# A change to a kernel

A Trainium2 kernel in Tile. Each change is traced through the code before it is run; then its result is given, and at the end why.

## The inputs

From the reference program:

~~~python
D_MODEL = 1024
BATCH = 1
SEQ = 256
DEPTH = 2
N_EVEN = (DEPTH + 1) // 2
N_ODD = DEPTH // 2
HEAD_DIM = 64
CONV_W = 3
A_W = D_MODEL // 2
B_W = D_MODEL - A_W
POOL_WINDOWS = (2, 4, 8, 16)
N_POOL = len(POOL_WINDOWS)
POOL_G = B_W // N_POOL
EV_IN_W = 3 * A_W + B_W
MIX_W = A_W + B_W
H_FOX = D_MODEL // (2 * HEAD_DIM)
H_MOBA = D_MODEL // (2 * HEAD_DIM)
H_ATT = H_FOX + H_MOBA
ATT_W = H_ATT * HEAD_DIM
OD_IN_W = 3 * ATT_W + H_FOX
ATTN_SCALE = HEAD_DIM ** -0.5
FOX_Q_BLOCK = 128
MOBA_BLOCK = 256
MOBA_TOPK = 3
MOBA_Q_CHUNK = 32
T5_BUCKETS = 32
T5_MAX_DIST = 128
FORGET_BIAS_INIT = 2.0
D_FF = 2816
RMS_EPS = 1e-6
GRID_W = 64
CTX_LEN = 256
N_MIXERS = 2
N_A = (DEPTH + 1) // 2
N_B = DEPTH // 2
MLA_HEADS = 8
QK_NOPE = 128
QK_ROPE = 64
V_DIM = 128
QK_DIM = QK_NOPE + QK_ROPE
Q_LORA = 384
KV_LORA = 256
ROPE_THETA = 10000.0
Q_BLOCK = 128
GM_CHUNK = 128
GM_GROUPS = 8
GM_HALF = 2 * D_MODEL
GM_GROUP_DIM = GM_HALF // GM_GROUPS
FFN_HIDDEN = 4 * D_MODEL
N_MOD = 6
def setup_inputs(seed=0):
    out = dict(first_inputs(seed))
    for name, value in second_inputs(seed + 1).items():
        if name != "x":
            out[name + "_2"] = value
    return out
def setup_inputs(seed=0):
    import zlib
    import numpy as np
    out = dict(_drawn_inputs(seed))
    spreads = {}
    factors = {'ffn_conv_b': 7.127,
     'ctx_2': 3.587,
     'norm_mix_g_2': 3.264,
     'mla_q_a_norm_2': 8.0,
     'mla_kv_a_norm_2': 8.0,
     'mla_q_norm_2': 8.0,
     'mla_k_norm_2': 8.0,
     'gm_ln_g_2': 5.544,
     'gm_ln_b_2': 24.295,
     'gm_bs_2': 5.722,
     'norm_ffn_g_2': 4.521}
    for name, (base, spread) in spreads.items():
        noise = np.random.default_rng([zlib.crc32(name.encode()), seed]).standard_normal(out[name].shape)
        drawn = base * np.exp(spread * noise) if base else spread * noise
        out[name] = jnp.asarray(drawn.astype(out[name].dtype))
    for name, factor in factors.items():
        out[name] = (out[name] * factor).astype(out[name].dtype)
    return out
~~~

## The kernel

This version passes the check below. Parts that the changes do not touch are left out, as marked.

~~~python
import math
from contextlib import ExitStack
import numpy as np
import concourse.bass as bass
import concourse.tile as tile
from concourse import mybir
from concourse._compat import with_exitstack
F32 = mybir.dt.float32
F32R = mybir.dt.float32r
AF = mybir.ActivationFunctionType
ALU = mybir.AluOpType
AX = mybir.AxisListType
P = 128
T = 256
D = 1024
KT = D // P
EPS = 1e-6
NFF = 22
BIG = 1e30
KEEP_LAST = 2
HOLD = 1
CTX_AT = 4
P_IN_W = 4
STATS_AT = (0, 1, 2, 0, 0, 0, 0, 0)
ROOT_AT = 4
POST_STATS_AT = (2, 4, 5)
U_AFTER = ((0, 1), (), (2, 3), (4, 5, 6, 7))
PLAN_POST, PLAN_MOD, PLAN_CTX = "ffff", "fffn", "faaa"
RESCALE_AT = (0, 0, 0, 0, 0, 0, 0, 1, 0, 1, 0, 2, 1, 2, 1)
OD_TAKE_Q = [0] * 7 + [1] * 4
OD_TAKE_PV = [0] * 8 + [1, 0, 0]
OD_TAKE_S = [0] * 8 + [1, 1, 0]
GM_TAKE = [0, 0] + [2] * 6
ADA_OD = [1, 1, 0, 1, 1, 2, 2, 1, 0, 0, 1]
ADA_MLA = [1, 0, 0, 0, 0, 0, 1, 1, 0]
ADA_GMV = [3, 3, 4, 3]
ADA_GM = [1, 1, 2, 1, 1, 0, 0, 0]
NPIECE = 394
EV_COL = {"b": 0, "c": 512, "v": 1024, "p": 1536}
def _lay_in(w, c0):
    return w[:, c0 : c0 + P].reshape(-1, P, P).transpose(1, 0, 2).reshape(P, -1)
def _lay_out(w, k):
    return w[k * P : (k + 1) * P, :]
def _lay_tm(w, kp, c0, n):
    return w[2 * kp * P : (2 * kp + 2) * P, c0 : c0 + n].reshape(2, P, n).transpose(1, 0, 2).reshape(P, 2 * n)
def _piece(i, label):
    kind, *a = label
    if kind == "ev_in":
        return _lay_in(i["ev_w_in"][0], EV_COL[a[0]] + a[1] * P)
    if kind == "ev_pool":
        return i["ev_pool_w"][0].transpose(1, 0, 2).reshape(P, 4 * P)
    if kind == "ev_out":
        return _lay_out(i["ev_w_out"][0], a[0])
    if kind == "ffn_in":
        return _lay_in(i["ffn_w_in"][a[0]], a[1] * NFF * P + a[2] * P)
    if kind == "ffn_out":
        return _lay_out(i["ffn_w_out"][a[0]], a[1])
    if kind == "od_v":
        return _lay_tm(i["od_w_in"][0], a[1], 2048 + a[0] * 512, 512)
    if kind == "od_in":
        return _lay_in(i["od_w_in"][0], a[0] * 1024 + a[1] * P)
    if kind == "od_f":
        w = np.zeros((P, 8, P), np.float32)
        w[:, :, :8] = i["od_w_in"][0][:, 3072:].reshape(8, P, 8).transpose(1, 0, 2)
        return w.reshape(P, 1024)
    if kind == "od_out":
        return _lay_out(i["od_w_out"][0], a[0])
    if kind == "kv_a":
        return _lay_in(i["mla_wkv_a_2"][0], a[0] * P)
    if kind == "kv_pe":
        w = np.zeros((P, 8, P), np.float32)
        w[:, :, :64] = i["mla_wkv_a_2"][0][:, 256:320].reshape(8, P, 64).transpose(1, 0, 2)
        return w.reshape(P, 1024)
    if kind == "q_a":
        return _lay_in(i["mla_wq_a_2"][0], a[0] * P)
    if kind == "q_pe":
        w = i["mla_wq_b_2"][0].reshape(3, P, 8, 192)[:, :, 4 * a[0] : 4 * a[0] + 4, 128:]
        return w.reshape(3, P, 2, P).transpose(1, 2, 0, 3).reshape(P, 768)
    if kind == "q_n":
        w = i["mla_wq_b_2"][0].reshape(3, P, 8, 192)[:, :, 2 * a[0] : 2 * a[0] + 2, :128]
        return w.transpose(1, 2, 0, 3).reshape(P, 768)
    if kind == "kv_b":
        w = i["mla_wkv_b_2"][0].reshape(2, P, 8, 256)[:, :, 2 * a[0] : 2 * a[0] + 2]
        return w.transpose(1, 2, 0, 3).reshape(P, 1024)
    if kind == "wo":
        return _lay_out(i["mla_wo_2"][0], a[0])
    if kind == "w1":
        return _lay_in(i["ffn_w1_2"][a[0]], a[1] * P)
    if kind == "w2":
        return _lay_out(i["ffn_w2_2"][a[0]], a[1])
    if kind == "gm_v":
        return _lay_tm(i["gm_w_in_2"][0], a[1], 2048 + a[0] * 512, 512)
    if kind == "gm_u":
        return _lay_in(i["gm_w_in_2"][0], a[0] * P)
    if kind == "gm_ws":
        return i["gm_ws_2"][0].transpose(2, 0, 1).reshape(P, 1024)
    if kind == "gm_out":
        return _lay_out(i["gm_w_out_2"][0], a[0])
    raise KeyError(kind)
_VEC = [
    ("mixg", 16), ("ffng", 16), ("fing", 8), ("evcw", 12), ("evps", 4), ("fcw", 132), ("fcb", 44),
# ... lines 102 to 104 left out
VOFF = {}
# ... lines 106 to 109 left out
NVEC = _o
# ... lines 111 to 128 left out
PERM = np.concatenate([np.arange(16, 32), np.arange(0, 16), np.arange(48, 64), np.arange(32, 48)])
SIGN = np.concatenate([-np.ones(16), np.ones(16), -np.ones(16), np.ones(16)])
def _rows(i):
    pe = i["mla_k_norm_2"][0, 128:]
    row = np.concatenate([pe, pe[PERM]])
    return np.broadcast_to(row[None], (P, row.size))
NROW = 64 + 64
_CONST = [
# ... lines 137 to 139 left out
COFF = {}
# ... lines 141 to 144 left out
NCONST = _o
NHELD = COFF["maskp"]
# ... lines 147 to 166 left out
    sel = np.zeros((P, 6), f)
# ... lines 168 to 189 left out
def kernel_body(ctx, tc, wst, ada, xin, cin, vec, rows, con, hot, relb, crows, bsin, out, labels):
    nc = tc.nc
    sb = ctx.enter_context(tc.tile_pool(name="sb", bufs=1))
    pp = ctx.enter_context(tc.tile_pool(name="pp", bufs=8, space=bass.MemoryType.PSUM))
    dp = ctx.enter_context(tc.tile_pool(name="dp", bufs=1, space=bass.MemoryType.DRAM))
    BUFS = {"raw": 4, "wh": 4, "wl": 4, "ada": 2, "f1": 5, "f2": 7, "r2": 8, "yq": 8, "b4": 11, "rb": 3, "s": 32}
    def tl(shape, tag, dt=F32, name=None):
        return sb.tile(shape, dt, tag=tag, name=f"{tag}_{len(labels)}_", bufs=BUFS[tag])
    def keep(shape, name, dt=F32):
        return sb.tile(shape, dt, tag=name, name=name, bufs=1)
    def bank(shape=(P, 512)):
        return pp.tile(list(shape), F32, tag="ps", name="ps")
    ACT, V, PE = nc.scalar, nc.vector, nc.tensor
    def small(n):
        return tl([P, n], "s")
    def rawf(ap):
        return ap.bitcast(F32)
    mark = [None]
    hold = [None, 0]
    def split(hi, lo, src):
        ACT.activation(hi, src, AF.Copy)
        V.tensor_sub(lo, src, rawf(hi))
        mark[0] = nc.cur_bb.bb.instructions[-1]
    def mm3(o, lh, ll, rh, rl, start, stop):
        PE.matmul(o, lh, rh, start=start, stop=False, skip_group_check=True)
        PE.matmul(o, lh, rl, start=False, stop=False, skip_group_check=True)
        PE.matmul(o, ll, rh, start=False, stop=stop, skip_group_check=True)
    class Weights:
        raw = None
        early = {}
        def ahead(self, labs, tag=None):
            for lab in labs:
                t = (None, None) if tag is None else (tl([P, 1024], tag, F32R), tl([P, 1024], tag, F32R))
                self.early[lab] = self.next(lab, 1024, *t)
        def next(self, label, n=1024, hi=None, lo=None):
            if label in self.early:
                return self.early.pop(label)
            i = len(labels)
            labels.append(label)
            if i % 2 == 0:
                self.raw = tl([P, 2048], "raw")
                nc.sync.dma_start(self.raw, wst[i // 2])
            src = self.raw[:, (i % 2) * 1024 : (i % 2) * 1024 + n]
            if hi is None:
                hi, lo = tl([P, n], "wh", F32R), tl([P, n], "wl", F32R)
            if isinstance(hi, list):
                for i, t in enumerate(hi):
                    split(t[:, 0, :], t[:, 1, :], src[:, i * 512 : (i + 1) * 512])
            elif hold[1] > 0:
                hold[1] -= 1
                with tc.issue_after(hold[0]):
                    split(hi, lo, src)
            else:
                split(hi, lo, src)
            return hi, lo
    W = Weights()
# ... lines 246 to 253 left out
    def vcol(name, j=0, n=1):
        o = VOFF[name] + j
        return vc[:, o : o + n]
    def cst(name):
        o = COFF[name]
        return cs[:, o : o + dict(_CONST)[name]]
    def table(name, n, tag):
        t = tl([P, n], tag)
        nc.sync.dma_start(t, con[:, COFF[name] : COFF[name] + n])
        return t
    ident, rot, sel, icnt = cst("ident"), cst("rot"), cst("sel"), cst("icnt")
    mhalf = keep([P, 16], "mhalf")
    V.memset(mhalf, -0.5)
# ... lines 267 to 269 left out
    def rsqrt(dst, src, scale, n):
        V.tensor_scalar(dst, src, scale, EPS, op0=ALU.mult, op1=ALU.add)
        nc.gpsimd.tensor_tensor(dst, dst, mhalf[:, :n], op=ALU.pow)
    def colstat(ps, sq, first, last, w=None):
        for b in range(2):
            PE.matmul(ps[:, 2 * b : 2 * b + 2], sq[:, b * P : (b + 1) * P], ones2 if w is None else w,
                      start=first and b == 0, stop=last, skip_group_check=True)
    def fold(sq, prev=None):
        nc.gpsimd.tensor_tensor(sq[:, 0, :], sq[:, 0, :], sq[:, 1, :], op=ALU.add)
        if prev is not None:
            nc.gpsimd.tensor_tensor(sq[:, 0, :], sq[:, 0, :], prev[:, 0, :], op=ALU.add)
    def note(x, q, sq, plan):
        if plan[q] == "a":
            fold(sq, x.late.pop()[0])
        elif plan[q] == "f":
            fold(sq)
        x.late.append((sq, 1 if plan[q] in "fa" else 2, 2 * q))
        x.fed = q
    def stats(x, w=None):
        if x.late:
            sq, n, m = x.late.pop(0)
            for e in range(n):
                colstat(x.ps, sq[:, e, :], x.n == 0, not x.late and x.fed == 3 and e == n - 1, w and w[:, m + e, :])
                x.n += 1
    def stat2(ps, i=0):
        return ps[:, 0:4].rearrange("p (b two) -> p b two", two=2)[:, :, i]
    def row_bcast(r, copy=True):
        ps = bank()
        for b in range(2):
            PE.matmul(ps[:, b * P : (b + 1) * P], r[:, b : b + 1].to_broadcast([P, P]), ident, start=True, stop=True)
        if not copy:
            return ps[:, :T]
        rb = tl([P, T], "rb")
        V.tensor_copy(rb, ps[:, :T])
        return rb
    def xtiles(full=False):
        t = keep([P, KT, T + 2], "xh", F32R), keep([P, KT, T + 2], "xl", F32R)
        return t if full else tuple(a[:, :, :T] for a in t)
    class PostNorm:
        def __init__(self, g, early=False):
            self.g, self.ps, self.n, self.early, self.late = g, None, 0, early, []
            self.plan = "fffn" if early else PLAN_POST
        def feed(self, q):
            if self.ps is None:
                self.ps = bank()
                self.xh, self.xl = xtiles()
            sq = tl([P, 2, T], "f2")
            ACT.activation(sq, h[:, 2 * q : 2 * q + 2, :], AF.Square)
            for e in range(2):
                m = 2 * q + e
                g = self.g[:, m : m + 1]
                if self.early:
                    V.tensor_scalar_mul(self.xh[:, m, :], h[:, m, :], g)
                else:
                    ACT.activation(self.xh[:, m, :], h[:, m, :], AF.Copy, scale=g)
                V.scalar_tensor_tensor(self.xl[:, m, :], h[:, m, :], g, rawf(self.xh[:, m, :]), op0=ALU.mult, op1=ALU.subtract)
            note(self, q, sq, self.plan)
        def stats(self):
            stats(self)
        def finish(self):
            while self.late:
                stats(self)
            self.r = small(2)
            rsqrt(self.r, stat2(self.ps), 1.0 / D, 2)
            self.rb = row_bcast(self.r)
    class ModNorm:
        def __init__(self, src, gs, sh, dst=None, pre=None):
            self.src, self.gs, self.sh, self.dst, self.pre = src, gs, sh, dst, pre
            self.ps, self.n, self.late, self.cols = None, 0, [], None
            self.plan = "nnnn" if pre is not None else PLAN_CTX if dst else PLAN_MOD
        def feed(self, q):
            if self.ps is None:
                self.ps = bank()
                self.gain = self.gs()
                if self.pre is not None:
                    self.cols = keep([P, KT, 2], "cols")
                    V.memset(self.cols, 1.0)
                    V.tensor_mul(self.cols[:, :, 1], self.pre, self.pre)
                    V.tensor_scalar_add(self.cols[:, :, 1], self.cols[:, :, 1], EPS)
                    g2 = small(8)
                    V.tensor_mul(g2, self.gain, self.pre)
                    self.gain = g2
                if self.dst is None:
                    self.uh, self.ul = xtiles(True)
                    self.xh, self.xl = self.uh[:, :, :T], self.ul[:, :, :T]
                    sh = self.sh.unsqueeze(2).to_broadcast([P, KT, 2])
                    split(self.uh[:, :, T:], self.ul[:, :, T:], sh)
                else:
                    self.xh, self.xl = self.dst
            sq = tl([P, 2, T], "f2")
            for e in range(2):
                ACT.activation(sq[:, e, :], self.src(2 * q + e), AF.Square)
            self.mark = nc.cur_bb.bb.instructions[-1]
            note(self, q, sq, self.plan)
            if self.dst is None:
                for m in U_AFTER[q]:
                    g = self.gain[:, m : m + 1]
                    ACT.activation(self.xh[:, m, :], self.src(m), AF.Copy, scale=g)
                    V.scalar_tensor_tensor(self.xl[:, m, :], self.src(m), g, rawf(self.xh[:, m, :]), op0=ALU.mult, op1=ALU.subtract)
        def stats(self):
            stats(self, self.cols)
        def root(self):
            while self.late:
                stats(self, self.cols)
            self.r = r = small(2)
            if self.pre is None:
                rsqrt(r, stat2(self.ps), 1.0 / D, 2)
            else:
                V.tensor_scalar(r, stat2(self.ps, 1), 1.0 / D, EPS * EPS, op0=ALU.mult, op1=ALU.add)
                nc.gpsimd.tensor_tensor(r, r, mhalf[:, :2], op=ALU.pow)
        def finish(self):
            self.rb = row_bcast(self.r, copy=False)
        def high(self, q):
            t = tl([P, 2, T], "f2")
            for e in range(2):
                m = 2 * q + e
                V.scalar_tensor_tensor(t[:, e, :], self.src(m), self.gain[:, m : m + 1], self.rb, op0=ALU.mult, op1=ALU.mult)
                ACT.activation(self.xh[:, m, :], t[:, e, :], AF.Identity, bias=self.sh[:, m : m + 1])
            return t
        def low(self, q, t):
            for e in range(2):
                m = 2 * q + e
                V.scalar_tensor_tensor(self.xl[:, m, :], t[:, e, :], self.sh[:, m : m + 1], rawf(self.xh[:, m, :]), op0=ALU.add, op1=ALU.subtract)
        def split(self):
            t = [self.high(q) for q in range(4)]
            hold[:] = nc.cur_bb.bb.instructions[-1], HOLD
            for q in range(4):
                self.low(q, t[q])
    def raw_pair(w, x, ahead=(), fill=None):
        pb = [bank(), bank()]
        for k in range(KT):
# ... lines 401 to 408 left out
            if k == ROOT_AT:
                x.root()
                x.finish()
        late = fill() if fill else ()
        rb = tl([P, T], "rb")
        ACT.activation(rb, x.rb, AF.Copy)
        x.split()
        for f in late:
            f()
        y, c = tl([P, 2, T], "f2"), small(2)
        for m in range(2):
            V.tensor_copy(c[:, m : m + 1], pb[m][:, T : T + 1])
            V.tensor_mul(y[:, m, :], pb[m][:, :T], rb)
        return y, c
    def in_pair(la, lb, x, w=None, hook=None, lo_last=False):
        ps = bank([P, 2, T])
        if w:
            for k in range(KT):
                if hook and k in POST_STATS_AT:
                    hook()
                s = slice(k * P, (k + 1) * P)
                for m in range(2):
                    if lo_last:
                        PE.matmul(ps[:, m, :], w[m][0][:, s], x.xh[:, k, :], start=k == 0 and m == 0, stop=False, skip_group_check=True)
                        PE.matmul(ps[:, m, :], w[m][1][:, s], x.xh[:, k, :], start=False, stop=False, skip_group_check=True)
                    else:
                        mm3(ps[:, m, :], w[m][0][:, s], w[m][1][:, s], x.xh[:, k, :], x.xl[:, k, :], k == 0 and m == 0, k == KT - 1)
            if lo_last:
                for k in range(KT):
                    s = slice(k * P, (k + 1) * P)
                    for m in range(2):
                        PE.matmul(ps[:, m, :], w[m][0][:, s], x.xl[:, k, :], start=False, stop=k == KT - 1, skip_group_check=True)
        else:
            for m, lab in enumerate((la, lb)):
                wh, wl = W.next(lab)
                for k in range(KT):
                    s = slice(k * P, (k + 1) * P)
                    mm3(ps[:, m, :], wh[:, s], wl[:, s], x.xh[:, k, :], x.xl[:, k, :], k == 0, k == KT - 1)
        return ps
    def tm_block(lab, c, x, w=(), hook=None):
        pb = [bank(), bank()]
        for kp in range(4):
            wh, wl = w[kp] if kp < len(w) else W.next((lab, c, kp))
            if hook and kp >= 1:
                hook()
            for b in range(2):
# ... lines 455 to 460 left out
    class Out:
        def __init__(self, label, ntiles, done, nxt=None):
            self.label, self.left, self.keep_last, self.done, self.nxt = label, ntiles, KEEP_LAST, done, nxt
            self.queue, self.acc, self.first = [], None, True
        def push(self, hi, lo, idx):
            self.queue.append((hi, lo, idx))
        def take(self, n=1):
            for _ in range(n):
                if self.queue and self.left > self.keep_last:
                    self._one()
        def _one(self):
            hi, lo, idx = self.queue.pop(0)
            if self.acc is None:
                self.acc = [bank([P, 2, T]) for _ in range(4)]
            wh, wl = W.next((*self.label, idx))
            for m in range(KT):
                s = slice(m * P, (m + 1) * P)
                mm3(self.acc[m // 2][:, m % 2, :], wh[:, s], wl[:, s], hi, lo, self.first and m % 2 == 0, False)
            self.first = False
            self.left -= 1
        def finish(self, ahead=(), more=()):
            W.ahead(more, "b4")
            while self.left > self.keep_last:
                self._one()
            w = [(W.next((*self.label, idx)), hi, lo) for hi, lo, idx in self.queue]
            ahead = [W.next(lab) for lab in ahead]
            for q in range(4):
                for m in (2 * q, 2 * q + 1):
                    s = slice(m * P, (m + 1) * P)
                    for i, ((wh, wl), hi, lo) in enumerate(w):
                        mm3(self.acc[q][:, m % 2, :], wh[:, s], wl[:, s], hi, lo, False, i == len(w) - 1)
                if self.nxt is not None and q == 3:
                    self.nxt.stats()
                self.done(q, self.acc[q])
                if self.nxt is not None:
                    self.nxt.feed(q)
            return ahead
    mod = [keep([P, 48], "mod0"), keep([P, 48], "mod1")]
    modc = keep([P, 16], "modc")
    def ada_steps():
        junk, ccrow = tl([P, 1024], "b4"), tl([P, 1024], "b4")
        nc.sync.dma_start(crow, crows[0].partition_broadcast(P))
        nc.sync.dma_start(ccrow, crows[1].partition_broadcast(P))
        ACT.activation(crow, crow, AF.Silu)
        ACT.activation(ccrow, ccrow, AF.Silu)
        for l in range(2):
            for c in range(48):
                raw = tl([P, 1024], "ada")
                nc.sync.dma_start(raw, ada[l, c])
                if l == 0 and c < 16:
                    V.tensor_tensor_reduce(junk, raw, ccrow, 1.0, 0.0, ALU.mult, ALU.add, modc[:, c : c + 1])
                    yield
                V.tensor_tensor_reduce(raw, raw, crow, 1.0, 0.0, ALU.mult, ALU.add, mod[l][:, c : c + 1])
                if c % 8 == 7:
                    g = slice(c - 7, c + 1)
                    b = vcol("adab", l * 48 + c - 7, 8)
                    if l == 0 and c < 16:
                        V.tensor_add(modc[:, g], modc[:, g], b)
                    V.tensor_add(mod[l][:, g], mod[l][:, g], b)
# ... lines 520 to 522 left out
    def ada_step(n=1):
        for _ in range(max(0, n)):
            if ada_n[0] < 112:
                with tc.issue_after(mark[0]):
                    next(ada_it)
                ada_n[0] += 1
    def mvec(t, s):
        return t[:, s * 8 : s * 8 + 8]
    def gain(g, t, s):
        def make():
            o = small(8)
            V.scalar_tensor_tensor(o, mvec(t, s), 1.0, g, op0=ALU.add, op1=ALU.mult)
            return o
        return make
    toep = []
    def make_toeplitz():
        ht = tl([32, 384], "f2")
        nc.sync.dma_start(ht, hot[:32])
        nc.sync.dma_start(rl, relb)
        nc.sync.dma_start(rw, rows)
        ps = bank()
        PE.matmul(ps[:8, :384], rl, ht, start=True, stop=True)
        mk = tl([8, 384], "f2")
        nc.sync.dma_start(mk, hot[32:40])
        tv = tl([8, 384], "f2")
        V.tensor_add(tv, ps[:8, :384], mk)
        scr = dp.tile([8, 512], F32, name="scr_t5")
        nc.sync.dma_start(scr[:, :384], tv)
        for i in range(2):
            t = tl([P, 4, T], "b4")
            src = bass.AP(tensor=scr.tensor, offset=scr.offset + i * 4 * 512, ap=[[1, P], [512, 4], [1, T]])
            nc.sync.dma_start(t, src)
            toep.append(t)
    def conv3(dst, src, w, bias=None):
        if bias is None:
            ACT.activation(dst, src, AF.Copy, scale=w[2])
        else:
            ACT.activation(dst, src, AF.Identity, scale=w[2], bias=bias)
        V.scalar_tensor_tensor(dst[:, 1:], src[:, : T - 1], w[1], dst[:, 1:], op0=ALU.mult, op1=ALU.add)
        V.scalar_tensor_tensor(dst[:, 2:], src[:, : T - 2], w[0], dst[:, 2:], op0=ALU.mult, op1=ALU.add)
    n0 = PostNorm(vcol("mixg", 0, 8), early=True)
    labels += [("ev_in", "c", 0), ("ev_in", "v", 0)]
    raw0 = tl([P, 2, 1024], "raw")
    w_first = [(tl([P, 1024], "wh", F32R), tl([P, 1024], "wl", F32R)) for _ in range(2)]
    for q in range(4):
        s = slice(2 * q * P, (2 * q + 2) * P)
        if q > 0:
            nc.sync.dma_start(h[:, 2 * q : 2 * q + 2, :], xin[:, 2 * q : 2 * q + 2, :])
        nc.sync.dma_start(raw0[:, :, s], wst[0].rearrange("p (m c) -> p m c", m=2)[:, :, s])
        for m in range(2):
            split(w_first[m][0][:, s], w_first[m][1][:, s], raw0[:, m, s])
        n0.feed(q)
    ps_first = in_pair(None, None, n0, w=w_first)
    ps_second = in_pair(("ev_in", "b", 0), ("ev_in", "p", 0), n0)
    nc.sync.dma_start(cs, con[:, :NHELD])
    for _ in range(4):
        n0.stats()
    ps_third = in_pair(("ev_in", "c", 1), ("ev_in", "v", 1), n0)
    n0.finish()
    ev_ahead = {("c", 0): ps_first, ("b", 0): ps_second, ("c", 1): ps_third}
    def ev_pair(a, b, j):
        return ev_ahead[a, j] if (a, j) in ev_ahead else in_pair(("ev_in", a, j), ("ev_in", b, j), n0)
    def resid(q, ps):
        V.tensor_add(h[:, 2 * q : 2 * q + 2, :], ps, h[:, 2 * q : 2 * q + 2, :])
    n1 = PostNorm(vcol("ffng", 0, 8))
    o = Out(("ev_out",), 8, resid, n1)
    pad = [tl([P, 16 + T], "f2") for _ in range(3)]
    for t in pad:
        V.memset(t[:, :16], 0.0)
    pwh, pwl = tl([P, 512], "b4", F32R), tl([P, 512], "b4", F32R)
    def ev_pool(j, pr):
        ps = bank()
        g = slice(j * P, (j + 1) * P)
        mm3(ps[:, :T], pwh[:, g], pwl[:, g], pr[:, 0, :], pr[:, 1, :], True, True)
        yr = tl([P, 2, T], "yq", F32R)
        sc = vcol("evps", j)
        ACT.activation(yr[:, 0, :], ps[:, :T], AF.Copy, scale=sc)
        V.scalar_tensor_tensor(yr[:, 1, :], ps[:, :T], sc, rawf(yr[:, 0, :]), op0=ALU.mult, op1=ALU.subtract)
        return yr
    rb2 = tl([P, T], "rb")
    V.tensor_mul(rb2, n0.rb, n0.rb)
    pools, late = [], []
    for j in range(4):
        ps = ev_pair("c", "v", j)
# ... lines 607 to 619 left out
        V.tensor_mul(y, y, cn)
        yr = tl([P, 2, T], "yq", F32R)
        split(yr[:, 0, :], yr[:, 1, :], y)
        o.push(yr[:, 0, :], yr[:, 1, :], j)
# ... lines 624 to 634 left out
        split(pr2[:, 0, :], pr2[:, 1, :], pv)
        late.append(pr2)
        if j > 0:
            pools.append(ev_pool(j - 1, late[j - 1]))
    o.take(2)
    pools.append(ev_pool(3, late[3]))
    for j in range(4):
        o.push(pools[j][:, 0, :], pools[j][:, 1, :], 4 + j)
    ahead = o.finish([("ffn_in", 0, 0, 0), ("ffn_in", 0, 1, 0)])
    def conv_ffn(l, x, nxt, each, first, after=(), more=()):
        o = Out(("ffn_out", l), NFF, resid, nxt)
        for j in range(NFF):
            if j == 0:
                ps = in_pair(None, None, x, first, x.stats)
                x.finish()
            else:
                ps = in_pair(("ffn_in", l, 0, j), ("ffn_in", l, 1, j), x)
            t = tl([P, 2, T], "f2")
            V.tensor_mul(t, ps, x.rb.unsqueeze(1).to_broadcast([P, 2, T]))
            a = tl([P, T], "f1")
            conv3(a, t[:, 0, :], [vcol("fcw", (l * 3 + i) * NFF + j) for i in range(3)], vcol("fcb", l * NFF + j))
            ACT.activation(a, a, AF.Silu)
            V.tensor_mul(a, a, t[:, 1, :])
            yr = tl([P, 2, T], "yq", F32R)
            split(yr[:, 0, :], yr[:, 1, :], a)
            o.push(yr[:, 0, :], yr[:, 1, :], j)
# ... lines 661 to 665 left out
    def each0(j):
        ada_step()
        if j == 10:
            make_toeplitz()
# ... lines 670 to 674 left out
    def od_v(c, w=(), hook=None):
        pb = tm_block("od_v", c, n2, w, hook)
        if hook:
            n2.finish()
        s = slice(c * 512, (c + 1) * 512)
        for b in range(2):
            ACT.activation(vh[b][:, s], pb[b], AF.Copy, scale=n2.r[:, b : b + 1])
            V.scalar_tensor_tensor(vl[b][:, s], pb[b], n2.r[:, b : b + 1], rawf(vh[b][:, s]), op0=ALU.mult, op1=ALU.subtract)
# ... lines 683 to 702 left out
    scr = dp.tile([8, T], F32, name="scr_f")
# ... lines 704 to 716 left out
    def od_bias(i):
        t = tl([P, 2, 384], "b4")
        for e in range(2):
            hd = 2 * i + e
            fr = frow[hd // 4][:, hd % 4, :]
            V.scalar_tensor_tensor(t[:, e, 0:P], fr[:, 0:P], fcol[:, hd : hd + 1], maskp[:, 0:P], op0=ALU.subtract, op1=ALU.add)
            V.scalar_tensor_tensor(t[:, e, P:], fr, fcol[:, 8 + hd : 9 + hd], maskp[:, P:], op0=ALU.subtract, op1=ALU.add)
        nbs.append(t)
    qk, att, aps, pts = {}, {}, {}, {}
    def half_in(ps, e, lab):
        wh, wl = W.next(lab)
        for k in range(KT):
            c = slice(k * P, (k + 1) * P)
            mm3(ps[:, e, :], wh[:, c], wl[:, c], n2.xh[:, k, :], n2.xl[:, k, :], k == 0, k == KT - 1)
    def od_q(m):
        aps[m] = bank([P, 2, T])
        half_in(aps[m], 0, ("od_in", 0, m))
    def od_k(m):
        ps = aps.pop(m)
        half_in(ps, 1, ("od_in", 1, m))
        t = tl([P, 2, T], "f2")
        V.tensor_mul(t, ps, rbx)
        th, tlo = tl([P, 2, T], "r2", F32R), tl([P, 2, T], "r2", F32R)
        ACT.activation(th, t, AF.Copy)
        nc.gpsimd.tensor_tensor(tlo, t, rawf(th), op=ALU.subtract)
        qk[m] = (th, tlo)
    def od_S(m):
        th, tlo = qk.pop(m)
        for e in range(2):
# ... lines 746 to 752 left out
            L = tl([P, 384], "f2")
# ... lines 754 to 769 left out
    def od_T(m):
        pa, pb = bank([P, 2, T]), bank([P, 2, P])
        for e in range(2):
            L = att.pop(2 * m + e)
            for i in range(2):
                PE.transpose(pa[:, e, i * P : (i + 1) * P], L[:, i * P : (i + 1) * P], ident)
            PE.transpose(pb[:, e, :], L[:, T:], ident)
        ah, al, b = [tl([P, 2, T], "r2", F32R) for _ in range(3)]
        split(ah, al, pa)
        b = b.rearrange("p i (e t) -> p i e t", e=2)
        split(b[:, 0], b[:, 1], pb)
        pts[m] = ah, al, b
    def od_PV(m):
        ps = bank([P, 2, T])
        c = slice(m * P, (m + 1) * P)
        ah, al, b = pts.pop(m)
        mm3(ps, vh[0][:, c], vl[0][:, c], ah, al, True, False)
        mm3(ps[:, :, P:], vh[1][:, c], vl[1][:, c], b[:, 0], b[:, 1], False, True)
        yr = tl([P, 2, T], "yq", F32R)
        for e in range(2):
            r = slice(64 * e, 64 * e + 64)
            split(yr[r, 0, :], yr[r, 1, :], ps[r, e, :])
        o.push(yr[:, 0, :], yr[:, 1, :], m)
# ... lines 793 to 814 left out
    def kv_latent(x, half, w=None):
        if w is None:
            ps = in_pair(("kv_a", 0), ("kv_a", 1), x)
        else:
            ps, c = raw_pair(w, x, [("q_a", 1), ("q_a", 2)])
            for m in range(2):
                V.tensor_scalar_add(ps[:, m, :], ps[:, m, :], c[:, m : m + 1])
        sq = tl([P, 2, T], "f2")
        ACT.activation(sq, ps, AF.Square)
        yield
        if w is None:
            wh, wl = W.next(("kv_pe",))
            pp_ = bank()
            for k in range(KT):
                c = slice(k * P, (k + 1) * P)
                mm3(pp_[:, :T], wh[:, c], wl[:, c], x.xh[:, k, :], x.xl[:, k, :], k == 0, k == KT - 1)
        else:
            pair = in_pair(None, None, x, [W.next(("kv_pe",)), W.next(("q_a", 0))], lo_last=True)
            pp_ = pair[:, 0, :]
            cx["q_a"] = pair[:, 1, :]
        pf = tl([64, T], "f1")
        V.tensor_copy(pf, pp_[:64, :T])
        yield
        st = bank()
        fold(sq)
        colstat(st, sq[:, 0, :], True, True)
        t = slice(half * T, (half + 1) * T)
        r = small(2)
        rsqrt(r, stat2(st), 1.0 / 256, 2)
        yield
        rb = row_bcast(r)
        cn = tl([P, 2, T], "f2")
        for j in range(2):
            V.scalar_tensor_tensor(cn[:, j, :], ps[:, j, :], vcol("kvan", j), rb, op0=ALU.mult, op1=ALU.mult)
        split(ckh[:, :, t], ckl[:, :, t], cn)
        ps = bank()
        for b in range(2):
            PE.transpose(ps[:, b * 64 : b * 64 + 64], pf[:, b * P : (b + 1) * P], ident[:64, :64])
        pe = tl([P, 2, 64], "f1")
        V.tensor_copy(pe, ps[:, 0:P].rearrange("p (b f) -> p b f", f=64))
        sq = tl([P, 2, 64], "f1")
        for b in range(2):
            ACT.activation(sq[:, b, :], pe[:, b, :], AF.Square, accum_out=sspe[:, 2 * half + b : 2 * half + b + 1])
        gk = rw[:, 0:64].unsqueeze(1).to_broadcast([P, 2, 64])
        dst = kpe[:, 2 * half : 2 * half + 2, :]
        V.tensor_mul(dst, pe, gk)
        if half == 1:
            cs_t = table("cost", 256, "f1").rearrange("p (i b f) -> p i b f", i=2, f=64)
            V.tensor_mul(dst, dst, cs_t[:, 0])
            gp = rw[:, 64:128].unsqueeze(1).to_broadcast([P, 2, 64])
            sg = tl([P, 2, 64], "f1")
            V.tensor_mul(sg, cs_t[:, 1], gp)
            rt = tl([P, 2, 64], "f1")
            for q in range(4):
                V.tensor_copy(rt[:, :, 16 * q : 16 * q + 16], pe[:, :, 16 * (q ^ 1) : 16 * (q ^ 1) + 16])
            V.tensor_mul(rt, rt, sg)
            V.tensor_add(dst, dst, rt)
# ... lines 872 to 883 left out
                def __init__(self, a):
                    self.a = a
                def __getitem__(self, key):
                    p, k, t = key
                    return self.a[k // 4][p, k % 4, t]
# ... lines 889 to 908 left out
    def gated(gm):
        def done(q, ps):
            for m in (2 * q, 2 * q + 1):
                V.scalar_tensor_tensor(h[:, m, :], ps[:, m % 2, :], gm[:, m : m + 1], h[:, m, :], op0=ALU.mult, op1=ALU.add)
        return done
    kvw, kvs, kvt, kpt, sm = {0: cx["kv_b"]}, {}, {}, {}, {}
    def kv_mm(hd, tp):
        a, e = hd // 2, hd % 2
        if a not in kvw:
            kvw[a] = W.next(("kv_b", a))
        if tp == 0:
            kvs[hd] = (tl([P, 2, 4, P], "b4", F32R), tl([P, 4, P], "f2"), small(4))
        wh, wl = kvw[a]
        vt, kf, ss = kvs[hd]
        junk = tl([P, 2, P], "f1")
        ps = bank([P, 2, T])
        for i in range(2):
            tb = 2 * tp + i
            t = slice(tb * P, (tb + 1) * P)
            for k in range(2):
                c = slice((2 * e + k) * T, (2 * e + k + 1) * T)
                mm3(ps[:, i, :], ckh[:, k, t], ckl[:, k, t], wh[:, c], wl[:, c], k == 0, k == 1)
        tt = slice(2 * tp, 2 * tp + 2)
        ACT.activation(kf[:, tt, :], ps[:, :, 0:P], AF.Copy)
        for i in range(2):
            tb = 2 * tp + i
            ACT.activation(junk[:, i, :], kf[:, tb, :], AF.Square, accum_out=ss[:, tb : tb + 1])
        split(vt[:, 0, tt, :], vt[:, 1, tt, :], ps[:, :, P:])
    cqh, cql = tl([P, 3, T], "b4", F32R), tl([P, 3, T], "b4", F32R)
    qa_sq, qst = [], []
    def q_a(j):
        if j == 0:
            ps = cx["q_a"]
        else:
            ps = bank()
            wh, wl = W.next(("q_a", j))
            for k in range(KT):
                s = slice(k * P, (k + 1) * P)
                mm3(ps[:, :T], wh[:, s], wl[:, s], m0.xh[:, k, :], m0.xl[:, k, :], k == 0, k == KT - 1)
        sq = tl([P, T], "f1")
        ACT.activation(sq, ps[:, :T], AF.Square)
        qa_sq.append(sq)
        g = vcol("qan", j)
        ACT.activation(cqh[:, j, :], ps[:, :T], AF.Copy, scale=g)
        V.scalar_tensor_tensor(cql[:, j, :], ps[:, :T], g, rawf(cqh[:, j, :]), op0=ALU.mult, op1=ALU.subtract)
    def q_a_stat(j):
        if j == 0:
            qst.append(bank())
        colstat(qst[0], qa_sq[j], j == 0, j == 2)
    lat1 = kv_latent(m0, 1, first)
    next(lat1)
    r1 = small(2)
    rsqrt(r1, stat2(m0.ps), 1.0 / D, 2)
    kv_mm(0, 0)
    kv_mm(1, 0)
    next(lat1)
    q_a(0)
    q_a(1)
    next(lat1)
    rb1 = row_bcast(r1)
    q_a_stat(0)
    next(lat1, None)
    q_a(2)
    q_a_stat(1)
    kv_mm(0, 1)
    q_a_stat(2)
    rc = small(2)
    rsqrt(rc, stat2(qst[0]), 1.0 / 384, 2)
    rc2 = small(2)
    V.scalar_tensor_tensor(rc2, rc, 1.0 / 192, rc, op0=ALU.mult, op1=ALU.mult)
    rcs = small(2)
    V.tensor_scalar_mul(rcs, rc, 192.0 ** -0.5)
    kv_mm(1, 1)
    n4 = ModNorm(lat, gain(vcol("nfg", 0, 8), mod[0], 4), mvec(mod[0], 3))
    o = Out(("wo",), 8, gated(mvec(mod[0], 2)), n4)
    qnh, qnl = xtiles()
    qph, qpl = tl([P, 4, T], "b4", F32R), tl([P, 4, T], "b4", F32R)
    qs = {}
    def q_mm(ps, w):
        wh, wl = w
        for m in range(2):
            for k in range(3):
                s = slice((m * 3 + k) * P, (m * 3 + k + 1) * P)
                mm3(ps[:, m, :], wh[:, s], wl[:, s], cqh[:, k, :], cql[:, k, :], k == 0, k == 2)
    def q_pe(a):
        ps = bank([P, 2, T])
        q_mm(ps, W.next(("q_pe", a), 768))
        sq = tl([P, 2, T], "f2")
        ACT.activation(sq, ps, AF.Square)
        g = tl([P, 2, T], "f2")
        ACT.activation(g, ps, AF.Copy, scale=vcol("qnp"))
        qs["p", a] = sq, g
    def q_rot(a):
        g = qs["p", a][1]
        rp = bank([P, 2, T])
        PE.matmul(rp, rot, g, start=True, stop=True)
        rt = tl([P, 2, T], "f2")
        V.tensor_mul(rt, rp, rope[:, T:].unsqueeze(1).to_broadcast([P, 2, T]))
        V.tensor_mul(g, g, rope[:, :T].unsqueeze(1).to_broadcast([P, 2, T]))
        V.tensor_add(g, g, rt)
        split(qph[:, 2 * a : 2 * a + 2, :], qpl[:, 2 * a : 2 * a + 2, :], g)
    def q_nope(a):
        ps = bank([P, 2, T])
        q_mm(ps, W.next(("q_n", a), 768))
        sq = tl([P, 2, T], "f2")
        ACT.activation(sq, ps, AF.Square)
        qs["n", a] = sq
        th, tlo = qnh[:, 2 * a : 2 * a + 2, :], qnl[:, 2 * a : 2 * a + 2, :]
        g = vcol("qnn")
        ACT.activation(th, ps, AF.Copy, scale=g)
        V.scalar_tensor_tensor(tlo, ps, g, rawf(th), op0=ALU.mult, op1=ALU.subtract)
    qsum = bank()
    def q_stat(kind, a):
        sq = qs.pop((kind, a))
        for i in range(2):
            x, m, cols = (sq[0][:, i, :], 2 * a + i, sel[:, 4:6]) if kind == "p" else (sq[:, i, :], a, sel[:, 2 * i : 2 * i + 2])
            for b in range(2):
                PE.matmul(qsum[:, 8 * b + 2 * m : 8 * b + 2 * m + 2], x[:, b * P : (b + 1) * P], cols,
                          start=kind == "p" and a == 0 and i == 0 and b == 0, stop=kind == "n" and i == 1, skip_group_check=True)
    fq = small(16)
    def q_scale():
        for b in range(2):
            V.tensor_scalar(fq[:, 8 * b : 8 * b + 8], qsum[:, 8 * b : 8 * b + 8], rc2[:, b : b + 1], EPS, op0=ALU.mult, op1=ALU.add)
        nc.gpsimd.tensor_tensor(fq, fq, mhalf, op=ALU.pow)
        for b in range(2):
            V.tensor_scalar_mul(fq[:, 8 * b : 8 * b + 8], fq[:, 8 * b : 8 * b + 8], rcs[:, b : b + 1])
    rks = {}
    def kv_root(hd):
        rks[hd] = rk = small(4)
        V.tensor_add(rk, kvs[hd][2], sspe)
        rsqrt(rk, rk, 1.0 / 192, 4)
    def kv_norm(hd):
        a, e = hd // 2, hd % 2
        vt, kf, ss = kvs[hd]
        rk = rks.pop(hd)
        V.tensor_mul(kf, kf, rk.unsqueeze(2).to_broadcast([P, 4, P]))
        if e == 0:
            sm[a] = tl([P, 4, P], "f2")
        V.tensor_mul(sm[a][:, :, 64 * e : 64 * e + 64], kpe, rk.unsqueeze(2).to_broadcast([P, 4, 64]))
    def kv_T(hd):
        a, e = hd // 2, hd % 2
        vt, kf, ss = kvs.pop(hd)
        ps = bank()
        for tb in range(4):
            PE.transpose(ps[:, tb * P : (tb + 1) * P], kf[:, tb, :], ident)
        kth, ktl = tl([P, 512], "r2", F32R), tl([P, 512], "r2", F32R)
        g = vcol("knn")
        ACT.activation(kth, ps, AF.Copy, scale=g)
        V.scalar_tensor_tensor(ktl, ps, g, rawf(kth), op0=ALU.mult, op1=ALU.subtract)
        kvt[hd] = (kth, ktl), vt
    def kpe_T(a):
        ps = bank()
        for tb in range(4):
            PE.transpose(ps[:, tb * P : (tb + 1) * P], sm[a][:, tb, :], ident)
        kpt[a] = tl([P, 2, 512], "b4", F32R)
        split(kpt[a][:, 0, :], kpt[a][:, 1, :], ps)
    def mla_S(hd):
# ... lines 1066 to 1071 left out
        for b in range(2):
            t = slice(b * P, (b + 1) * P)
            sc.append(bank())
            mm3(sc[b], qnh[:, hd, t], qnl[:, hd, t], kth, ktl, True, False)
        for b in range(2):
            t = slice(b * P, (b + 1) * P)
            ps = sc[b]
            mm3(ps, qph[r, a, t], qpl[r, a, t], pt[r, 0, :], pt[r, 1, :], False, True)
            f = fq[:, 8 * b + hd : 8 * b + hd + 1]
            st = small(2)
            V.tensor_reduce(st[:, 0:1], ps, AX.X, ALU.max, negate=True)
            V.tensor_mul(st[:, 0:1], st[:, 0:1], f)
            ACT.activation(pr[:, b, :], ps, AF.Exp, scale=f, bias=st[:, 0:1], accum_out=st[:, 1:2])
# ... lines 1085 to 1087 left out
    def mla_T(hd):
        ph, pl = [tl([P, 4, T], tag if hd < P_IN_W else "b4", F32R) for tag in ("wh", "wl")]
        pr = att.pop(hd)
        for b in range(2):
            ps = bank()
            for kb in range(4):
                PE.transpose(ps[:, kb * P : (kb + 1) * P], pr[:, b, kb * P : (kb + 1) * P], ident)
            src = ps.rearrange("p (a b) -> p a b", a=4)
            t = slice(b * P, (b + 1) * P)
            split(ph[:, :, t], pl[:, :, t], src)
        pts[hd] = (ph, pl)
    def mla_PV(hd):
        vt = kvt.pop(hd)[1]
        ps = bank()
        ph, pl = pts.pop(hd)
        for kb in range(4):
            mm3(ps[:, :T], vt[:, 0, kb, :], vt[:, 1, kb, :], ph[:, kb, :], pl[:, kb, :], kb == 0, kb == 3)
        yr = tl([P, 2, T], "yq", F32R)
        split(yr[:, 0, :], yr[:, 1, :], ps[:, :T])
        o.push(yr[:, 0, :], yr[:, 1, :], hd)
    rope = table("cosf", 512, "yq")
    hm = [0]
    def rescale(i):
        if i < len(RESCALE_AT):
            for _ in range(RESCALE_AT[i]):
                m = hm[0]
                hm[0] += 1
                with tc.issue_after(mark[0]):
                    V.scalar_tensor_tensor(h[:, m, :], h[:, m, :], vcol("fing", m), rb1, op0=ALU.mult, op1=ALU.mult)
    kv_root(0)
    q_pe(0)
    kv_root(1)
    q_pe(1)
    kv_norm(0)
    kv_norm(1)
    q_rot(0)
    rescale(0)
    q_stat("p", 0)
    q_nope(0)
    rescale(1)
    q_rot(1)
    rescale(2)
    q_stat("p", 1)
    q_nope(1)
    rescale(3)
    q_stat("n", 0)
    kv_T(0)
    q_nope(2)
    rescale(4)
    q_stat("n", 1)
    kv_T(1)
    kpe_T(0)
    q_nope(3)
    rescale(5)
    q_stat("n", 2)
    kv_mm(2, 0)
    rescale(6)
    q_stat("n", 3)
    q_scale()
    kv_mm(2, 1)
    rescale(7)
    kv_root(2)
    mla_S(0)
    rescale(8)
    kvw[2] = W.next(("kv_b", 2))
    kv_mm(3, 0)
    rescale(9)
    kv_mm(3, 1)
    rescale(10)
    kv_root(3)
    kv_norm(2)
    kv_norm(3)
    for hd in range(9):
        if hd + 1 < 8:
            mla_S(hd + 1)
        if hd >= 7:
            o.take()
        if hd >= 1:
            mla_PV(hd - 1)
        if hd + 3 < 8 and hd:
            kv_norm(hd + 3)
        if hd + 2 < 8:
            kv_T(hd + 2)
        if 5 <= hd < 8:
            o.take()
# ... lines 1173 to 1178 left out
        if hd == 1:
            kvw[3] = W.next(("kv_b", 3))
        if hd % 2 == 0 and hd < 6:
            kpe_T(hd // 2 + 1)
        ada_step(ADA_MLA[hd])
# ... lines 1184 to 1187 left out
    ahead = o.finish([("w1", 0, 0), ("w1", 0, 1)], [("w1", 0, 2), ("w1", 0, 3)])
    def sq_mlp(l, x, done, nxt, each, first, after=(), more=()):
        o = Out(("w2", l), 32, done, nxt)
        for j in range(16):
            if j == 0:
                r, c = raw_pair(first, x, [("w1", l, 4), ("w1", l, 5)])
                for m in range(2):
                    ACT.activation(r[:, m, :], r[:, m, :], AF.Relu, bias=c[:, m : m + 1])
            else:
                labs = ("w1", l, 2 * j), ("w1", l, 2 * j + 1)
                if j == 1:
                    ps = in_pair(None, None, x, [W.next(a) for a in labs], lo_last=True)
                else:
                    ps = in_pair(*labs, x)
                r = tl([P, 2, T], "f2")
                ACT.activation(r, ps, AF.Relu)
            V.tensor_mul(r, r, r)
            rh, rlo = tl([P, 2, T], "yq", F32R), tl([P, 2, T], "yq", F32R)
            split(rh, rlo, r)
            for i in range(2):
# ... lines 1208 to 1218 left out
    def each2(j):
        ada_step(2 if j < 15 else 80 - ada_n[0])
        if j == 14:
            W.next(("gm_ws",), 1024, ws)
    ahead = sq_mlp(0, n4, gated(mvec(mod[0], 5)), m1, each2, ahead, [("gm_u", 0), ("gm_u", 1)], [("gm_u", 2), ("gm_u", 3)])
    rsum = []
    def row_sums():
        rsum.append(tl([P, 1024], "b4"))
        late = []
        for i in range(2):
            ps = bank()
            c = slice(i * 512, (i + 1) * 512)
            PE.matmul(ps, ones_r, ws[i][:, 0, :], start=True, stop=False)
            PE.matmul(ps, ones_r, ws[i][:, 1, :], start=False, stop=True)
            late.append(lambda d=rsum[0][:, c], ps=ps: ACT.activation(d, ps, AF.Copy))
        return late
    n5 = ModNorm(lat, gain(vcol("nfg", 8, 8), mod[1], 4), mvec(mod[1], 3))
    o = Out(("gm_out",), 16, gated(mvec(mod[1], 2)), n5)
    ug = {}
    def gm_u(g, w=None):
        if w:
            ug[g], c = raw_pair(w, m1, [("gm_v", 0, 0), ("gm_v", 0, 1)], fill=row_sums)
            for m in range(2):
                ACT.activation(ug[g][:, m, :], ug[g][:, m, :], AF.Gelu, bias=c[:, m : m + 1])
            return
        labs = ("gm_u", 2 * g), ("gm_u", 2 * g + 1)
        ps = in_pair(None, None, m1, [W.next(a) for a in labs], lo_last=True) if g == 1 else in_pair(*labs, m1)
        ug[g] = tl([P, 2, T], "f2")
        ACT.activation(ug[g], ps, AF.Gelu)
# ... lines 1248 to 1266 left out
    def gm_ln(i):
        for b in range(2):
            V.tensor_scalar(vg[b][i], vg[b][i], mvs[b][:, 0:1], mvs[b][:, 2:3], op0=ALU.subtract, op1=ALU.mult)
            hi, lo = tl([P, 1024], "b4", F32R), tl([P, 1024], "b4", F32R)
            split(hi, lo, vg[b][i])
            vn[b, i] = (hi, lo)
# ... lines 1273 to 1310 left out
    def last(q, ps):
        for m in (2 * q, 2 * q + 1):
            V.scalar_tensor_tensor(h[:, m, :], ps[:, m % 2, :], gf[:, m : m + 1], h[:, m, :], op0=ALU.mult, op1=ALU.add)
        nc.sync.dma_start(out[:, 2 * q : 2 * q + 2, :], h[:, 2 * q : 2 * q + 2, :])
    sq_mlp(1, n5, last, None, lambda j: ada_step(), ahead)
_SHAPES = [
# ... lines 1317 to 1320 left out
def build(nc, tctx):
    args = [nc.dram_tensor(n, s, F32, kind="ExternalInput").ap() for n, s in _SHAPES]
    args.append(nc.dram_tensor("out", (P, KT, T), F32, kind="ExternalOutput").ap())
    labels = []
    with tctx(nc) as tc:
        kernel_body(tc, *args, labels)
    assert (len(labels) + 1) // 2 * 2 == NPIECE, len(labels)
    return labels
# ... lines 1329 to 1357 left out
~~~

## The check

Each version is built for the chip and then run in the instruction-level simulator with its race detector on. The run must end, and the outputs must be finite and agree with the reference within bounds. A version can fail by a data race, a semaphore race, a deadlock, NaN or inf, wrong values, a read of memory that it has not written, or a refusal by the build. The simulator fills memory that was never written with NaN and refuses most reads of bytes that still belong to an earlier tile. Tile gives a tile its slot at its first write; tiles of one tag take their slots in the order in which the code first writes them, while other ready work may be reordered; a deadlock over slots is found when the kernel is built.

## Change 1, to the kernel above

~~~diff
--- before.py
+++ after.py
@@ -25,7 +25,7 @@
 ROOT_AT = 4
 POST_STATS_AT = (2, 4, 5)
 U_AFTER = ((0, 1), (), (2, 3), (4, 5, 6, 7))
-PLAN_POST, PLAN_MOD, PLAN_CTX = "ffff", "fffn", "faaa"
+PLAN_POST, PLAN_MOD, PLAN_CTX = "faaf", "faan", "faaa"
 RESCALE_AT = (0, 0, 0, 0, 0, 0, 0, 1, 0, 1, 0, 2, 1, 2, 1)
 OD_TAKE_Q = [0] * 7 + [1] * 4
 OD_TAKE_PV = [0] * 8 + [1, 0, 0]
@@ -308,7 +308,7 @@
     class PostNorm:
         def __init__(self, g, early=False):
             self.g, self.ps, self.n, self.early, self.late = g, None, 0, early, []
-            self.plan = "fffn" if early else PLAN_POST
+            self.plan = PLAN_POST
         def feed(self, q):
             if self.ps is None:
                 self.ps = bank()
@@ -489,7 +489,7 @@
                     s = slice(m * P, (m + 1) * P)
                     for i, ((wh, wl), hi, lo) in enumerate(w):
                         mm3(self.acc[q][:, m % 2, :], wh[:, s], wl[:, s], hi, lo, False, i == len(w) - 1)
-                if self.nxt is not None and q == 3:
+                if self.nxt is not None and len(self.nxt.late) > 2:
                     self.nxt.stats()
                 self.done(q, self.acc[q])
                 if self.nxt is not None:
@@ -575,7 +575,7 @@
     ps_first = in_pair(None, None, n0, w=w_first)
     ps_second = in_pair(("ev_in", "b", 0), ("ev_in", "p", 0), n0)
     nc.sync.dma_start(cs, con[:, :NHELD])
-    for _ in range(4):
+    for _ in range(2):
         n0.stats()
     ps_third = in_pair(("ev_in", "c", 1), ("ev_in", "v", 1), n0)
     n0.finish()
@@ -947,14 +947,15 @@
                 mm3(ps[:, :T], wh[:, s], wl[:, s], m0.xh[:, k, :], m0.xl[:, k, :], k == 0, k == KT - 1)
         sq = tl([P, T], "f1")
         ACT.activation(sq, ps[:, :T], AF.Square)
+        if qa_sq:
+            nc.gpsimd.tensor_tensor(sq, sq, qa_sq.pop(), op=ALU.add)
         qa_sq.append(sq)
         g = vcol("qan", j)
         ACT.activation(cqh[:, j, :], ps[:, :T], AF.Copy, scale=g)
         V.scalar_tensor_tensor(cql[:, j, :], ps[:, :T], g, rawf(cqh[:, j, :]), op0=ALU.mult, op1=ALU.subtract)
-    def q_a_stat(j):
-        if j == 0:
-            qst.append(bank())
-        colstat(qst[0], qa_sq[j], j == 0, j == 2)
+    def q_a_stat():
+        qst.append(bank())
+        colstat(qst[0], qa_sq[0], True, True)
     lat1 = kv_latent(m0, 1, first)
     next(lat1)
     r1 = small(2)
@@ -966,12 +967,10 @@
     q_a(1)
     next(lat1)
     rb1 = row_bcast(r1)
-    q_a_stat(0)
     next(lat1, None)
     q_a(2)
-    q_a_stat(1)
     kv_mm(0, 1)
-    q_a_stat(2)
+    q_a_stat()
     rc = small(2)
     rsqrt(rc, stat2(qst[0]), 1.0 / 384, 2)
     rc2 = small(2)
@@ -1012,19 +1011,21 @@
         q_mm(ps, W.next(("q_n", a), 768))
         sq = tl([P, 2, T], "f2")
         ACT.activation(sq, ps, AF.Square)
+        for e in range(2):
+            r = slice(64 * e, 64 * e + 64)
+            nc.gpsimd.tensor_tensor(sq[r, e, :], sq[r, e, :], qs["p", a // 2][0][r, a % 2, :], op=ALU.add)
         qs["n", a] = sq
         th, tlo = qnh[:, 2 * a : 2 * a + 2, :], qnl[:, 2 * a : 2 * a + 2, :]
         g = vcol("qnn")
         ACT.activation(th, ps, AF.Copy, scale=g)
         V.scalar_tensor_tensor(tlo, ps, g, rawf(th), op0=ALU.mult, op1=ALU.subtract)
     qsum = bank()
-    def q_stat(kind, a):
-        sq = qs.pop((kind, a))
+    def q_stat(a):
+        sq = qs.pop(("n", a))
         for i in range(2):
-            x, m, cols = (sq[0][:, i, :], 2 * a + i, sel[:, 4:6]) if kind == "p" else (sq[:, i, :], a, sel[:, 2 * i : 2 * i + 2])
             for b in range(2):
-                PE.matmul(qsum[:, 8 * b + 2 * m : 8 * b + 2 * m + 2], x[:, b * P : (b + 1) * P], cols,
-                          start=kind == "p" and a == 0 and i == 0 and b == 0, stop=kind == "n" and i == 1, skip_group_check=True)
+                PE.matmul(qsum[:, 8 * b + 2 * a : 8 * b + 2 * a + 2], sq[:, i, b * P : (b + 1) * P], sel[:, 2 * i : 2 * i + 2],
+                          start=a == 0 and i == 0 and b == 0, stop=i == 1, skip_group_check=True)
     fq = small(16)
     def q_scale():
         for b in range(2):
@@ -1122,27 +1123,25 @@
     kv_norm(1)
     q_rot(0)
     rescale(0)
-    q_stat("p", 0)
     q_nope(0)
     rescale(1)
     q_rot(1)
     rescale(2)
-    q_stat("p", 1)
     q_nope(1)
     rescale(3)
-    q_stat("n", 0)
+    q_stat(0)
     kv_T(0)
     q_nope(2)
     rescale(4)
-    q_stat("n", 1)
+    q_stat(1)
     kv_T(1)
     kpe_T(0)
     q_nope(3)
     rescale(5)
-    q_stat("n", 2)
+    q_stat(2)
     kv_mm(2, 0)
     rescale(6)
-    q_stat("n", 3)
+    q_stat(3)
     q_scale()
     kv_mm(2, 1)
     rescale(7)
~~~

### Trace

1. Hunks in order.
 - `PLAN_POST` becomes "faaf" and `PLAN_MOD` "faan". This touches f2 square tiles, `late` lists and gpsimd folds.
 - `PostNorm.plan` no longer depends on `early`.
 - `Out.finish` calls `nxt.stats()` when `len(late) > 2`, instead of at q == 3.
 - The first norm gets 2 `n0.stats()` calls instead of 4.
 - `q_a` adds the previous square on gpsimd (tag f1, [P, 256]). `q_a_stat()` makes one colstat, into one bank.
 - The calls `q_a_stat(0)` and `q_a_stat(1)` go.
 - `q_nope` adds the rope squares from `qs["p", a // 2][0]` into its own square (tag f2).
 - `q_stat(a)` pops only "n" and writes `qsum` columns from it.
 - The two `q_stat("p", ...)` calls go, and the rest are renamed.

2. PostNorm, plan "faaf". At q=0, fold and append (s0,1,0). At q=1, `x.late.pop()[0]` is s0, s1 takes the sum, and late = [(s1,1,2)]. At q=2, s2 takes s1. At q=3, "f" folds s3 alone, so late = [(s2,1,4),(s3,1,6)]. The first `n0.stats()` has x.n == 0, so start is true. The second pops s3, late is empty, fed == 3 and e == n-1 == 0, so stop is true. Two calls give all eight squares. `colstat` adds per-column sums linearly, so the value is unchanged apart from rounding. `x.n` counts 2 matmul groups, and nothing printed depends on 8.

3. ModNorm, plan "faan". q=3 appends (s3,2,6), so late is [(s2,1,4),(s3,2,6)] and the group takes three colstats. `root` drains whatever is left. With `pre` set the plan stays "nnnn", and `w[:, m + e, :]` still pairs each square with its own column. For the folded plans `self.cols` is None, so no weight is lost. Some of `raw_pair` is left out; its calls to `stats` are guarded by `if x.late`.

4. `Out.finish`. For "faaf" and "faan", late has length 1 at q=3, so no call is made. Could stats run before a fold that needs the popped tile? Length above 2 never arises under those plans. For "nnnn", lengths before q=0..3 are 0,1,2,3, giving one call at q=3 as before. In `conv_ffn`, `in_pair` hooks three times with two entries, and the third call finds `x.late` empty. This hunk closes.

5. `q_a`. j=0 appends sq0. j=1 adds sq0 into sq1 and appends; j=2 does the same. `qa_sq[0]` is then the sum of three. `q_a_stat()` follows `q_a(2)`, and `qst[0]` is read later by `stat2(qst[0])`. The operands are SBUF F32 on gpsimd, which is legal because no PSUM is involved. In code order, at most one square survives between calls, against one or two before.

6. Index check of the q_nope addition. In the `q_pe` layout, heads 4a..4a+3 with 64 columns each are reshaped to 2 x P, so slot m holds head 4a+2m in rows 0-63 and 4a+2m+1 in rows 64-127. `q_nope(a)` holds head 2a+e in slot e. For a=3, e=1: `qs["p", 1][0][64:128, 1, :]` is head 4+2+1 = 7, and sq[:, 1] is head 2*3+1 = 7. For a=0, e=0 it is head 0 in both. Rows match on both sides, so the start partitions (0 or 64) agree. The contents of `sel` are mostly left out; if its columns 0:4 select with ones, the sums match. The values are sound on the printed lines.

7. `qsum` start. The start flag is on a=0, i=0, b=0 only; other columns find clear bits and overwrite, and i=1 accumulates. For a=0, i=1 the same two columns get the second head's contribution. This is sound.

8. Lifetimes in tag f2, which has 7 slots ("f2": 7). How many are live when `q_rot(0)` writes `rt`? First writes in code order:
 - kf of head 0 from `kv_mm(0, 0)`, read until `kv_T(0)`;
 - kf of head 1 from `kv_mm(1, 0)`, read until `kv_T(1)`;
 - (the `cn` tile comes and goes);
 - `q_pe(0)`: sqp0, g0; `q_pe(1)`: sqp1, g1;
 - `kv_norm(0)`: `sm[0] = tl([P, 4, P], "f2")`, read until `kpe_T(0)`;
 - `q_rot(0)`: rt0.
 Live before rt0: kf0, kf1, sqp0, g0, sqp1, g1, sm0 = 7. rt0 is the eighth and needs a release.

9. Old version at that point: the only reader of sqp0 was `q_stat("p", 0)`, PE matmuls needing sqp0, `sel` and the `qsum` bank. None depends on rt0, so they could be scheduled ahead of it and free sqp0. The count agrees with a passing build.

10. New version: who can release one of the seven without rt0?
 - g0: `V.tensor_mul(g, g, ...)`, then `V.tensor_add(g, g, rt)` and the split follow. Needs rt0.
 - g1: `q_rot(1)` needs its own rt, whose first write comes after rt0 in the tag.
 - sqp0: readers are now the gpsimd adds in `q_nope(0)` and `q_nope(1)`. Each adds into that call's sq, an f2 tile first written after rt0.
 - sqp1: read in `q_nope(2)` and `q_nope(3)`, later still.
 - kf0, kf1, sm0: released by the transposes in `kv_T(0)`, `kv_T(1)` and `kpe_T(0)`.

11. Could the `kv_T(0)` transposes run early? Their operand kf is ready after `kv_norm(0)`. They write a fresh tile of tag "ps". First writes of "ps" in code order are rp0 (`q_rot(0)`), the `q_nope(0)` bank, rp1, the `q_nope(1)` bank, `qsum`, then the `kv_T(0)` bank. `qsum = bank()` is called earlier, but its slot comes at its first write, now `PE.matmul(qsum[...], sq[:, i, ...])` in `q_stat(0)`. That matmul reads the square of `q_nope(0)`, an f2 tile behind rt0. Tiles of one tag are first written in code order, so the `kv_T(0)` bank cannot precede `qsum`. `kv_T(1)` and `kpe_T(0)` come after it. In the old version `qsum` was first written from sqp0, which was free of this chain.

12. The cycle: rt0 waits for an f2 slot. The slots wait on `q_nope(0)`'s square (f2, after rt0), on rt0 itself, or on `kv_T(0)`. `kv_T(0)` waits behind `qsum`'s first write, which waits on `q_nope(0)`'s square. No member can move, and no reordering of other ready work helps.

13. Remaining places, briefly. `rescale` and `rope` allocate no f2 tile. The new adds on sq have legal SBUF operands, and Tile orders them before `q_stat`. No unwritten memory is read.

14. Weighing. Norm plans, stats counts, head indices and accumulation flags all hold. The fault is the extended life of sqp0 in a tag already filled to 7 of 7, together with `qsum`'s later first write. It is met while slots are assigned, before any value is computed. The forecast is a deadlock over slots found by the build.

Verdict before the run: it deadlocks (chance of passing: 5 in 100).

### Result

The version deadlocked.

~~~text
DeadlockException: Deadlock detected!
Tile f2_202__7834 (needed by I-7835, InstTensorTensor from kernel.py::1005) is waiting for a slot of tag 'f2' of pool 'sb' (bufs=7); all of that tag's slots are held by f2_200__7506, f2_200__7528, f2_201__7792, f2_201__7794, f2_202__7823, f2_202__7825, f2_202__7828.
Tile raw_217__9068 (needed by I-9069, InstDMACopy from kernel.py::231) is waiting for a slot of tag 'raw' of pool 'sb' (bufs=4); all of that tag's slots are held by raw_209__8375, raw_211__8786, raw_213__8923, raw_215__9016.
If the tiles on a line above must be live at the same time, raise bufs= for their tag or give some of them another tag.
  line 1333, in kernel: labels = build(nc, tile.TileContext)
  line 1324, in build: with tctx(nc) as tc:
~~~

## Trying a fix

Steps 8 to 12 found this: `f2_202__7834`, needed by I-7835 at line 1005, is `rt` of `q_rot(0)`; its seven holders are step 8's count. The `raw` line names a weight load stalled behind it. The rope squares need slots outside f2, and equally sized yq already holds `rope`.

~~~diff
--- before.py
+++ after.py
@@ -993,5 +993,5 @@
         ps = bank([P, 2, T])
         q_mm(ps, W.next(("q_pe", a), 768))
-        sq = tl([P, 2, T], "f2")
+        sq = tl([P, 2, T], "yq")
         ACT.activation(sq, ps, AF.Square)
         g = tl([P, 2, T], "f2")
~~~

At `rt` of `q_rot(0)`, f2 then holds two `kf`, two `g` and `sm[0]`, so `rt` is the sixth of 7. In yq, `rope` and two squares make three of 8, all with their last reads before the first `mla_PV`. The tile size fits and no space is added. The risks are a left-out holder of yq and a later fault that the deadlock hid; both look small. Chance of passing: 88 in 100.

The patched version passed the check.

The run confirms that the build and the check pass with the rope squares in yq; the patched version was not run on a chip. The patch cures the fault for the check and keeps the change, spending two yq slots. "The rope squares need slots outside f2" is too strong: moving both `g` tiles frees as many. That the `raw` load was "stalled behind it" is only likely.

## Why change 1 failed

The rule that decides the case is stated with the check: tiles of one tag are first written in code order, and a deadlock over slots is found when the kernel is built. Before the change, `q_stat("p", 0)` read the first rope square with matmuls that needed no later f2 tile, so its slot could come free for `rt`.

On a chip. The build stops while the instructions are being ordered, so no program exists and nothing reaches a chip.

The trace in hindsight. The forecast was right, and by the real cause. Steps 8 to 12 decided it, and they hold. Step 6 rested on the left-out contents of `sel`, and step 3 partly on the left-out part of `raw_pair`. The failure settles neither, but the patched version keeps those folds and head additions, so its pass supports the values. That pass also speaks for the norm plans and stats counts of steps 2 to 5, though no run tested those hunks alone.

To carry over. When a change makes a tile's last read wait for a later first write of the same tag, directly or through other tiles, count that tag's live tiles at every first write in between, and check whether a tile of another tag whose first write moved too now blocks the other releases.
